# A change to a kernel

A Trainium2 kernel in raw Bass. Each change is traced through the code before it is run; then its result is given, and at the end why.

## The inputs

From the reference program:

~~~python
D_MODEL = 1024
BATCH = 1
SEQ = 2048
DEPTH = 1
D_MIX = D_MODEL
D_CONV = D_MIX // 2
CONV_KERNEL = 31
D_GLA_V = D_MIX - D_CONV
D_GLA_K = D_GLA_V // 2
GLA_HEADS = 4
HEAD_K = D_GLA_K // GLA_HEADS
HEAD_V = D_GLA_V // GLA_HEADS
GATE_RANK = 16
GATE_TAU = 16.0
CHUNK = 64
D_FF = ((8 * D_MODEL + 3 * 256 - 1) // (3 * 256)) * 256
D_IN = 2 * D_CONV + 2 * D_GLA_K + 2 * D_GLA_V + GATE_RANK
EPS = 1e-6
kernel_name = "hybrid_conv_gla_adaln_block"
_drawn_inputs = setup_inputs
def setup_inputs(seed: int = 0) -> dict:
    key = jax.random.key(seed)
    ks = jax.random.split(key, 20)
    f32 = jnp.float32
    def nrm(k, shape, scale):
        return jax.random.normal(k, shape, f32) * scale
    return {
        "x": nrm(ks[0], (BATCH, SEQ, D_MODEL), 1.0),
        "c": nrm(ks[1], (BATCH, D_MODEL), 1.0),
        "w_ada": nrm(ks[2], (DEPTH, D_MODEL, 6 * D_MODEL), D_MODEL ** -0.5),
        "b_ada": nrm(ks[3], (DEPTH, 6 * D_MODEL), 0.02),
        "g_mix": 1.0 + nrm(ks[4], (DEPTH, D_MODEL), 0.02),
        "w_in": nrm(ks[5], (DEPTH, D_MODEL, D_IN), D_MODEL ** -0.5),
        "conv_w": nrm(ks[6], (DEPTH, CONV_KERNEL, D_CONV), CONV_KERNEL ** -0.5),
        "conv_b": nrm(ks[7], (DEPTH, D_CONV), 0.02),
        "ln_g": 1.0 + nrm(ks[8], (DEPTH, D_CONV), 0.02),
        "ln_b": nrm(ks[9], (DEPTH, D_CONV), 0.02),
        "w_a2": nrm(ks[10], (DEPTH, GATE_RANK, D_GLA_K), GATE_RANK ** -0.5),
        "b_a2": nrm(ks[11], (DEPTH, D_GLA_K), 0.02),
        "gla_norm_g": 1.0 + nrm(ks[12], (DEPTH, HEAD_V), 0.02),
        "w_out": nrm(ks[13], (DEPTH, D_MIX, D_MODEL), D_MIX ** -0.5),
        "g_ffn": 1.0 + nrm(ks[14], (DEPTH, D_MODEL), 0.02),
        "w_ffn_in": nrm(ks[15], (DEPTH, D_MODEL, 2 * D_FF), D_MODEL ** -0.5),
        "w_ffn_out": nrm(ks[16], (DEPTH, D_FF, D_MODEL), D_FF ** -0.5),
        "w_ada_final": nrm(ks[17], (D_MODEL, 2 * D_MODEL), D_MODEL ** -0.5),
        "b_ada_final": nrm(ks[18], (2 * D_MODEL,), 0.02),
        "g_final": 1.0 + nrm(ks[19], (D_MODEL,), 0.02),
    }
def setup_inputs(seed=0):
    import zlib
    import numpy as np
    out = dict(_drawn_inputs(seed))
    spreads = {}
    factors = {'g_mix': 4.868,
     'conv_b': 48.919,
     'ln_g': 64.0,
     'ln_b': 64.0,
     'b_a2': 8.0,
     'gla_norm_g': 8.0,
     'g_ffn': 15.584,
     'g_final': 9.499,
     'b_ada_final': 3.147}
    for name, (base, spread) in spreads.items():
        noise = np.random.default_rng([zlib.crc32(name.encode()), seed]).standard_normal(out[name].shape)
        drawn = base * np.exp(spread * noise) if base else spread * noise
        out[name] = __import__('jax').numpy.asarray(drawn.astype(out[name].dtype))
    for name, factor in factors.items():
        out[name] = (out[name] * factor).astype(out[name].dtype)
    return out
~~~

## The kernel

This version passes the check below. Parts that the changes do not touch are left out, as marked.

~~~python
from contextlib import ExitStack
import numpy as np
import concourse.bass as bass
from concourse import mybir
ALU = mybir.AluOpType
ACT = mybir.ActivationFunctionType
F32 = mybir.dt.float32
F32R = mybir.dt.float32r
U8 = mybir.dt.uint8
P = 128
EPS = 1e-6
RING = 3
NT = 512
# ... lines 14 to 16 left out
class Line:
    def __init__(self, sem, names, ahead=0):
        self.sem, self.names, self.next, self.ahead = sem, list(names), 0, ahead
# ... lines 20 to 23 left out
    def done(self, instruction, name):
        assert self.names[self.next] == name, (self.names[self.next], name)
        self.next = (self.next + 1) % len(self.names)
        instruction.then_inc(self.sem, 1)
    def wait(self, engine, unit, name):
        engine.wait_ge(self.sem, self.value(unit, name))
# ... lines 30 to 40 left out
def block_kernel(nc, x, c, w_ada, b_ada, g_mix, w_in, conv_w, conv_b, ln_g, ln_b, w_a2, b_a2,
                 gla_norm_g, w_out, g_ffn, w_ffn_in, w_ffn_out, w_ada_final, b_ada_final, g_final,
                 identity, level_masks, out):
    T, D = x.shape[1], x.shape[2]
    KD = D // P
    TB = T // 2
    HB = TB // NT
    assert HB == 2
    G = T // NT
    TAPS, DC = conv_w.shape[1], conv_w.shape[2]
    CT = DC // P
# ... lines 52 to 61 left out
    PAD = TAPS - 1
# ... lines 63 to 70 left out
    out2 = out.rearrange("a t d -> (a t) d")
    wada = w_ada.rearrange("a k m -> (a k) m")
# ... lines 73 to 76 left out
    with ExitStack() as ctx:
        def sem(name):
            return ctx.enter_context(nc.semaphore(name))
# ... lines 80 to 82 left out
        def at(name, offset, shape, dtype=F32):
            return nc.alloc_sbuf_tensor_at(name, [P, *shape], dtype, offset=base + offset)
        KB = 1024
        ident = at("ident", 0, [P])
        ones = at("ones", 512, [P])
        pvec = at("pvec", 1024, [112])
        taps = at("taps", 1472, [TAPS * CT])
# ... lines 90 to 102 left out
        HA = WO + 36 * KB
        HB_ = HA + 64 * KB
        RO = HA + 128 * KB
# ... lines 106 to 110 left out
        m_raw = at("m_raw", RO, [4, KD * P])
# ... lines 112 to 121 left out
        PW = PAD + NT + 2
# ... lines 123 to 125 left out
        conv_a = conv_buffers("_a", RO + 26 * KB, RO + 26 * KB + 8 * PW)
# ... lines 127 to 151 left out
        y_hi = at("y_hi", HB_, [KD, TB], F32R)
        y_lo = at("y_lo", HB_ + 32 * KB, [KD, TB], F32R)
        h2_hi = at("h2_hi", HB_, [KD, TB], F32R)
        h2_lo = at("h2_lo", HB_ + 32 * KB, [KD, TB], F32R)
        xacc = at("xacc", RO, [KD, TB])
        def per_half(name, offsets, shape):
            return [at(f"{name}{b}", o, shape) for b, o in enumerate(offsets)]
        cin = per_half("cin", (HA + 36 * KB, HA), [HB, CT, NT])
        o_late = per_half("o_late", (HA, HA + 16 * KB), [VT, NT])
        og_late = per_half("og_late", (HA + 8 * KB, HA + 24 * KB), [VT, NT])
        o_early = at("o_early", HB_ + 48 * KB, [VT, TB])
        og_early = at("og_early", HB_ + 16 * KB, [VT, TB])
# ... lines 164 to 170 stand in the diff
        n_t = per_half("n_t", (HA + 40 * KB, HA + 4 * KB), [2, NT])
        n_rs = per_half("n_rs", (HA + 44 * KB, HA + 8 * KB), [TB])
        ssq = at("ssq", RO + 32 * KB, [NT])
        act_hi = at("act_hi", HA + 36 * KB, [2, TB], F32R)
        act_lo = at("act_lo", HA + 44 * KB, [2, TB], F32R)
        sil = at("sil", HA + 52 * KB, [2, NT])
        af = at("af", HA + 56 * KB, [2, NT])
        e_out = at("e_out", HA + 36 * KB, [2, D])
        e_sq = at("e_sq", HA + 52 * KB, [2, NT])
        e_rs = at("e_rs", HA + 56 * KB, [TB])
        banks = [ctx.enter_context(nc.psum_tensor(f"bank{b}", [P, NT], F32)) for b in range(RING)]
        side = ctx.enter_context(nc.psum_tensor("side", [P, 8 - RING, NT], F32))
        proj = nc.dram_tensor("proj", [NA, P, T], F32, kind="Internal").ap()
        convd = nc.dram_tensor("convd", [CT, P, T], F32, kind="Internal").ap()
# ... lines 185 to 205 left out
        def half(h):
            return slice(h * NT, (h + 1) * NT)
# ... lines 208 to 211 left out
        setup_p = Line(sem("setup_p"), ["rows", "taps"])
        setup_v = Line(sem("setup_v"), ["ones", "eps", "pvec", "taps", "mask", "pad"])
        setup_a = Line(sem("setup_a"), ["cact"])
        w_loaded = [sem(f"w_loaded{s}") for s in range(RING)]
        w_high = sem("w_high")
        w_low = sem("w_low")
# ... lines 218 to 224 stand in the diff
        gains_v = Line(sem("gains_v"), ["g1", "g2", "gf"])
        x_loaded = [sem(f"x_loaded{g}") for g in range(G)]
# ... lines 227 to 232 left out
        stored = [sem(f"stored{b}") for b in range(RING)]
        cv_loaded = sem("cv_loaded")
        cv_a = Line(sem("cv_a"), ["sig"])
        cv_v = Line(sem("cv_v"), ["u"] + [f"tap{k}" for k in range(TAPS)] + ["sum"], ahead=1)
        cv_stored = sem("cv_stored")
# ... lines 238 to 244 left out
                     + [f"{s}{l}" for l in L for s in ("qa", "qb", "k")]
                     + [f"pick{l}" for l in L] + ["pickd", "st0", "st1", "gain", "on"], ahead=1)
        gla_a = Line(sem("gla_a"), ["zb0", "zb1", "zabs", "zexp", "zln", "qb0", "qb1", "abs", "ecum",
                                    "kdec0", "kdec1", "exp", "vn", "kn", "sq", "ln", "rstd"])
        gla_p = Line(sem("gla_p"), ["z", "vn", "kn", "lev", "diag", "o", "state", "ss"], ahead=1)
        c_loaded = sem("c_loaded")
        o_loaded = sem("o_loaded")
        x2_loaded = [sem(f"x2_loaded{s}") for s in range(3)]
        ln_p = Line(sem("ln_p"), [f"mean{h}" for h in range(HB)] + [f"v{h}{j}" for h in range(HB) for j in range(CT)])
        ln_a = Line(sem("ln_a"), [f"q{j}-{h}" for h in range(HB) for j in range(CT)]
                    + [f"{s}{h}" for s in ("ln", "rstd") for h in range(HB)])
# ... lines 256 to 260 left out
        TT = TB // P
        xt_p = Line(sem("xt_p"), [f"t{t}" for t in range(TT)])
        xt_a = Line(sem("xt_a"), [f"t{t}" for t in range(TT)])
# ... lines 264 to 276 left out
        e_p = Line(sem("e_p"), [f"ss{h}{k}" for h in range(HB) for k in range(KD)] + [f"t{t}" for t in range(TT)])
        e_c = Line(sem("e_c"), [f"t{t}" for t in range(TT)])
        out_stored = [sem(f"out_stored{s}") for s in range(2)]
        NAG = NA * HB
        FI = FT // 2
        NC0, GC0 = 2 * NA, 2 * NAG
        NH, GH = KD * HB + 6 * FI, KD * HB + (4 * HB + OUTS) * FI
# ... lines 284 to 290 stand in the diff
            if isinstance(it, int) and it == 0:
                return h * RING + s
            return s * HB + h
        def a_order(it):
# ... lines 295 to 301 stand in the diff
            return Place(b * NAG, a_group(it, s, h), it, NAG // AI // RING)
        def a_tile(it, s):
            t = it * RING + (s - 1)
            if isinstance(it, int) and it * RING + s == 0:
                return AL, (AL - 1) * P + RANK
            return t, t * P
        def stat(b, h):
            return side[:, 3 + h] if b else banks[h][:]
        block = ctx.enter_context(nc.Block())
        @block.sync
        def _(sp):
            def load(place, source):
                sp.wait_ge(w_low, place.number + 1)
                sp.dma_start(w_raw[:, place.slot], source).then_inc(w_loaded[place.slot], 16)
            def mod_first(m):
                for q in range(4):
# ... lines 318 to 337 stand in the diff
                    tiles(sp, KD, lambda i, s: load(Place(n0 + h * KD, s, i, 1), wout[:, :, bass.ds((i * RING + s) * P, P)]))
                nf = n0 + SPLIT
                with sp.Fori(0, FI) as i:
                    for f in range(2):
                        for u in range(2):
                            load(Place(nf, 2 * f + u, i, 2), wfi[:, :, bass.ds(i * (2 * P) + (f * P + u * DF), P)])
                    for f in range(2):
                        load(Place(nf, 4 + f, i, 2),
                             wfo[bass.ds(i * (2 * P) + f * P, P), :].rearrange("p (k m) -> p k m", k=KD))
        @block.gpsimd
# ... lines 348 to 358 stand in the diff
                halo = PAD if h else 0
                for buf, t0 in ((bufs[0], CV), (bufs[1], CG)):
                    pool.dma_start(buf[:, PAD - halo:PAD + NT],
                                   proj[bass.ds(j + t0, 1), :, h * NT - halo:(h + 1) * NT]
                                   .rearrange("a p t -> p (a t)")).then_inc(cv_loaded, 16)
            def conv_store(bufs, unit, j, h):
                cv_v.wait(pool, unit, "sum")
                waited()
                pool.dma_start(convd[bass.ds(j, 1), :, h * NT:(h + 1) * NT].rearrange("a p t -> p (a t)"),
                               bufs[2][:]).then_inc(cv_stored, 16)
            def gla_load(n):
                gla_p.wait(pool, n - 1, "diag")
                gla_v.wait(pool, n - 1, f"k{L[-1]}")
                waited()
                tok = bass.ds(n * C, C)
                pool.dma_start(g_al[0:RANK, :], proj[AL, P - RANK:P, tok]).then_inc(g_loaded, 16)
                pool.dma_start(g_qk[:], proj[Q:Q + 2 * KT, :, tok].rearrange("a p t -> p a t")).then_inc(g_loaded, 16)
                pool.dma_start(g_vt[:], proj[V:V + VT, :, tok].rearrange("a p t -> p a t")).then_inc(g_loaded, 16)
            def gla_store(n):
                gla_v.wait(pool, n, "on")
                waited()
                pool.dma_start(od[:, :, bass.ds(n * C, C)].rearrange("a p t -> p a t"),
# ... lines 381 to 390 stand in the diff
                pool.dma_start(oin[b][h], od[:, :, tokens(b, h)].rearrange("a p t -> p a t")).then_inc(o_loaded, 16)
                pool.dma_start(ogin[b][h], proj[OG:OG + VT, :, tokens(b, h)].rearrange("a p t -> p a t")).then_inc(o_loaded, 16)
            def x_load(b, t):
# ... lines 394 to 409 stand in the diff
                    prep_p.wait(pool, 2, f"k{KD - 1}")
                pool.dma_start(xnat[g][:], x2[g * NT:(g + 1) * NT, :].rearrange("(t p) d -> p t d", p=P)).then_inc(x_loaded[g], 16)
            for s in range(RING):
                pool.wait_ge(stored[s], 16 + NAG // RING * 16)
            pool.wait_ge(product, NAG)
            gla_load(0)
# ... lines 416 to 436 stand in the diff
            pool.wait_ge(g_stored, 16 * (CH2 - 1))
            og_load(0, 0)
            gla_store(CH2 - 1)
            pool.wait_ge(g_stored, 16 * CH2)
            og_load(0, 1)
            for t in range(3, TT):
                x_load(0, t)
            og_v.wait(pool, 0, f"lo{HB - 1}")
            gla_load(CH2)
            n_p.wait(pool, 0, f"ss{HB - 1}")
            for h, loops in ((2, CT), (3, CT - 1)):
                with pool.Fori(0, loops) as j:
                    n, unit = j + (CH2 + (h - 2) * CT), j + h * CT
                    conv_load(conv_d, unit, j, h)
                    gla_load(n + 1)
                    conv_store(conv_d, unit, j, h)
                    gla_store(n)
            conv_load(conv_d, 4 * CT - 1, CT - 1, 3)
# ... lines 455 to 461 stand in the diff
                x_load(1, t)
            og_load(1, 1)
            results(0)
            for t in range(3, TT):
                x_load(1, t)
            results(1)
            for s in range(2):
                pool.wait_ge(out_stored[s], 16 * TT)
        @block.scalar
        def _(act):
            for line in (prep_a, staged, f_a):
                line.begin(act)
            for s in stored:
                act.sem_inc(s, 16)
            def high(place, used):
                act.wait_ge(w_loaded[place.slot], place.uses * 16 + 16)
                if used is not None:
                    act.wait_ge(product, used)
                act.activation(w_hi[:, place.slot], w_raw[:, place.slot], ACT.Copy).then_inc(w_high, 1)
            def prep_rstd(g):
                act.wait_ge(x_loaded[g], 16)
                for t in range(4):
                    prep_a.wait(act, g - 1 if t == 0 else g, "xn3" if t == 0 else f"sq{t - 1}")
                    prep_a.done(act.activation(p_junk[:], xnat[g][:, t], ACT.Square, accum_out=ssq4[:, t:t + 1]), f"sq{t}")
                prep_a.wait(act, g, "sq3")
                prep_a.done(act.activation(rstd4[:], ssq4[:], ACT.Ln, scale=1.0 / D, bias=eps[:]), "ln")
# ... lines 488 to 493 left out
            def prep_high(g, k0, k1):
# ... lines 495 to 500 left out
                if g == 2 and k0 == 0:
                    act.wait_ge(cv_stored, 16 * CT)
# ... lines 503 to 512 left out
            def sigmoid(bufs, unit, h):
                act.wait_ge(cv_loaded, unit * 32 + 32)
                part = slice(0 if h else PAD, PAD + NT)
                cv_a.done(act.activation(bufs[1][:, part], bufs[1][:, part], ACT.Sigmoid), "sig")
            def gla_gate(n):
# ... lines 518 to 530 left out
                gla_a.done(act.activation(g_ecum[:], g_ecum[:], ACT.Ln, bias=ones[:, 0:1]), "zln")
# ... lines 532 to 549 left out
            def gla_squares(n):
                gla_p.wait(act, n, "o")
                act.wait_ge(g_stored, n * 16)
                gla_a.done(act.activation(g_rs[:], side[:, 0], ACT.Square), "sq")
            def gla_rstd(n):
                gla_p.wait(act, n, "ss")
# ... lines 556 to 562 stand in the diff
                            prep_rstd(prep)
                        if n == PREP_AT[prep] - 1:
                            prep_rows(prep)
                        if n == PREP_AT[prep]:
                            prep_high(prep, 0, 4)
                        if n == PREP_AT[prep] + 1:
                            prep_high(prep, 4, KD)
                    if n == gla_slots(it)[0] and chunk is not None:
                        gla_gate(chunk)
                    if n == 0 and conv is not None and chunk is None:
                        sigmoid(conv_a, *conv)
                    p = a_place(b, it, s, h)
                    act.wait_ge(product, p.number + 1)
                    act.wait_ge(stored[p.slot], p.uses * 16 + 16)
                    staged.done(act.activation(stage[:, p.slot], banks[p.slot][:], ACT.Copy), "copy")
                    if h == HB - 1:
                        high(Place(b * NA + RING, s, it, 1), p.number + 1)
                    staged.wait(act, p.number, "copy")
                    act.dma_start(proj[bass.ds(a_tile(it, s)[0], 1), :, b * TB + h * NT:b * TB + (h + 1) * NT]
                                  .rearrange("a p t -> p (a t)"), stage[:, p.slot]).then_inc(stored[p.slot], 16)
# ... lines 583 to 590 stand in the diff
                            gla_squares(chunk)
                            gla_rstd(chunk)
            act.dma_start(ident[:], identity).then_inc(const_in, 16)
# ... lines 594 to 596 left out
            act.dma_start(rows[0:TAPS * CT, 1, :], conv_w.rearrange("a t (j p) -> (a t j) p", p=P)).then_inc(const_in, 16)
# ... lines 598 to 606 left out
            in_proj(0, 0, prep=1)
            in_proj(0, 1)
            with act.Fori(0, CT) as j:
# ... lines 610 to 627 stand in the diff
                for h in range(HB):
                    ln_a.wait(act, b, f"ln{h}")
                    ln_a.done(act.activation(ln_rs[b][:, half(h)], ln_rs[b][:, half(h)], ACT.Exp, scale=-0.5), f"rstd{h}")
# ... lines 631 to 636 left out
            def y_silu(b, h, j):
                y_v.wait(act, b, f"n{h}{j}")
                y_a.done(act.activation(cin[b][:, h, j], cin[b][:, h, j], ACT.Silu, scale=vec("ln_g", j),
                                        bias=vec("ln_b", j)), f"y{h}{j}")
            def y_high(b, h, j):
                y_a.wait(act, b, f"y{h}{j}")
                y_a.done(act.activation(y_hi[:, j, half(h)], cin[b][:, h, j], ACT.Copy), f"hi{h}{j}")
# ... lines 644 to 648 left out
            def norm_rstd(b, h):
                n_p.wait(act, b, f"ss{h}")
                n_a.done(act.activation(n_rs[b][:, half(h)], side[:, 4], ACT.Ln, scale=1.0 / D, bias=eps[:]), f"ln{h}")
# ... lines 652 to 692 left out
            def final_out(b, h):
                for t in range(h * NT // P, (h + 1) * NT // P):
                    e_p.wait(act, b, f"t{t}")
                    if b or t >= 2:
                        act.wait_ge(out_stored[t % 2], 16 * ((b * TT + t) // 2))
# ... lines 698 to 705 left out
            for b in range(2):
# ... lines 707 to 777 left out
                if b == 0:
                    for h in range(2, 4):
                        with act.Fori(0, CT) as j:
                            ffn(j + (h - 2) * CT, chunk=j + (CH2 + (h - 2) * CT), conv=(j + h * CT, h))
                    with act.Fori(0, FI - 1 - 2 * CT) as j:
                        ffn(j + 2 * CT)
                    ffn(FI - 1, next_y=True)
                else:
                    with act.Fori(0, FI - 1) as i:
# ... lines 787 to 790 left out
        def _(dve):
            dve.sem_inc(w_low, RING)
            for line in (mod_v, prep_v, cv_v, gla_v, res_v, f_v, f_o):
# ... lines 794 to 798 left out
            def mod_sum(m, acc=None):
                acc = m_acc if acc is None else acc
                for k in range(KD):
                    if isinstance(m, int) and m < 2:
# ... lines 803 to 809 stand in the diff
                    else:
                        mod_v.wait(dve, m, f"k{k - 1}")
                        ins = dve.scalar_tensor_tensor(acc[:], raw, cact[:, k:k + 1], acc[:], ALU.mult, ALU.add)
                    mod_v.done(ins, f"k{k}")
            def mod_vec(m):
                mod_p.wait(dve, m, "sum")
                vec_v.done(dve.tensor_tensor(modv[:, bass.ds(m * KD, KD)], side[:, 4, 0:KD],
                                             pvec[:, bass.ds(m * KD, KD)], ALU.add), "vec")
            def prep_low(g, k0, k1):
                for k in range(k0, k1):
# ... lines 820 to 822 left out
            def conv_in(bufs, unit, j, h):
                cv, cg = bufs[0:2]
                part = slice(0 if h else PAD, PAD + NT)
                dve.wait_ge(cv_loaded, unit * 32 + 32)
                cv_a.wait(dve, unit, "sig")
                cv_v.wait(dve, unit - 1, "sum")
                cv_v.done(dve.tensor_tensor(cv[:, part], cv[:, part], cg[:, part], ALU.mult), "u")
                dve.wait_ge(cv_stored, unit * 16)
            def conv_taps(first, count, bufs, unit, j, h):
                for k in range(first, min(first + count, TAPS)):
                    a, tap = bufs[2 + k % 2], taps[:, bass.ds(j + k * CT, 1)]
                    cv_v.wait(dve, unit, f"tap{k - 2}" if k >= 2 else "u")
                    if k == 0:
                        ins = dve.tensor_scalar(a[:], bufs[0][:, 0:NT], tap, pvec[:, bass.ds(j + col["conv_b"], 1)],
                                                ALU.mult, ALU.add)
                    elif k == 1:
                        ins = dve.tensor_scalar(a[:], bufs[0][:, 1:1 + NT], tap, None, ALU.mult)
                    else:
                        ins = dve.scalar_tensor_tensor(a[:], bufs[0][:, k:k + NT], tap, a[:], ALU.mult, ALU.add)
                    cv_v.done(ins, f"tap{k}")
            def conv_out(bufs, unit, j, h):
                cv_v.wait(dve, unit, f"tap{TAPS - 1}")
                cv_v.wait(dve, unit, f"tap{TAPS - 2}")
                cv_v.done(dve.tensor_tensor(bufs[2][:], bufs[2][:], bufs[3][:], ALU.add), "sum")
# ... lines 847 to 905 left out
            def gla_out(n):
# ... lines 907 to 909 left out
                                                        side[:, 1, f * DV:(f + 1) * DV], ALU.mult, ALU.add), f"st{f}")
                gla_a.wait(dve, n, "rstd")
# ... lines 912 to 921 stand in the diff
                        gla_zero()
                        g_zero.wait(dve, 0, "one")
# ... lines 924 to 956 stand in the diff
            setup_v.done(dve.tensor_copy(pvec[:, 0:ncol], side[:, 0, 0:ncol]), "pvec")
            setup_p.wait(dve, 0, "taps")
            setup_v.done(dve.tensor_copy(taps[:], side[:, 1, 0:TAPS * CT]), "taps")
            setup_a.wait(dve, 0, "cact")
            mod_sum(0, m_acc)
            mod_sum(1, m_acc1)
            for s in range(RING):
                low(Place(0, s, 0, 1))
            mod_vec(0)
            mod_vec(1)
            vec_v.wait(dve, 1, "vec")
            gains_v.done(dve.scalar_tensor_tensor(gain1[:], modv[:, KD:2 * KD], 1.0,
                                                  pvec[:, col["g_mix"]:col["g_mix"] + KD], ALU.add, ALU.mult), "g1")
# ... lines 970 to 981 stand in the diff
                                                  pvec[:, col["g_ffn"]:col["g_ffn"] + KD], ALU.add, ALU.mult), "g2")
# ... lines 983 to 995 stand in the diff
                                                           ALU.mult, ALU.add), f"d{h}{j}")
            def normed(b, h, j):
                ln_a.wait(dve, b, f"rstd{h}")
                ln_v.wait(dve, b, f"d{h}{j}")
                y_v.done(dve.tensor_tensor(cin[b][:, h, j], cin[b][:, h, j], ln_rs[b][:, half(h)], ALU.mult), f"n{h}{j}")
            def y_low(b, h, j):
                y_a.wait(dve, b, f"hi{h}{j}")
                y_v.done(dve.tensor_tensor(y_lo[:, j, half(h)], cin[b][:, h, j], y_hi[:, j, half(h)].bitcast(F32),
# ... lines 1004 to 1152 left out
        def _(pe):
# ... lines 1154 to 1164 left out
            def mod_add(m, acc=None):
                acc = m_acc if acc is None else acc
                mod_v.wait(pe, m, f"k{KD - 1}")
# ... lines 1168 to 1228 left out
            def in_proj(b, it, chunk=None, prep=None, mods=()):
                for n, (s, h) in enumerate(a_order(it)):
                    if prep is not None:
                        if n == PREP_AT[prep]:
                            prep_turn(prep, 0, 4)
                        if n == PREP_AT[prep] + 1:
                            prep_turn(prep, 4, KD)
                    if h == 0:
                        low_made(Place(b * NA, s, it, 1))
                    first = isinstance(it, int) and it == 0 and s == 0
                    if chunk is not None and n == gla_slots(it)[0]:
                        gla_z(chunk)
                    p = a_place(b, it, s, h)
                    staged.wait(pe, p.number - RING, "copy")
                    parts(banks[p.slot][:], [(w_hi[:, s, k], w_lo[:, s, k], h_hi[b][:, k, half(h)], h_lo[b][:, k, half(h)])
                                             for k in range(KD)],
                          (lambda k: prep_v.wait(pe, 2 * b + h, f"lo{k}")) if first else None).then_inc(product, 1)
                    if chunk is not None:
                        if n == gla_slots(it)[1]:
                            gla_turn(chunk)
                        if n == gla_slots(it)[2]:
                            gla_scores(chunk)
                        if n == gla_slots(it)[3]:
                            gla_apply(chunk)
                            gla_norm(chunk)
                    if mods and n == 4:
                        mod_add(mods[0])
            pe.wait_ge(const_in, 16 * (1 + len(names) + 2))
            setup_p.done(pe.transpose(side[:, 0, 0:ncol], rows[0:ncol, 0, :], ident[0:ncol, 0:ncol]), "rows")
            setup_p.done(pe.transpose(side[:, 1, 0:TAPS * CT], rows[0:TAPS * CT, 1, :],
                                      ident[0:TAPS * CT, 0:TAPS * CT]), "taps")
            setup_v.wait(pe, 0, "taps")
# ... lines 1261 to 1264 left out
            in_proj(0, 0, prep=1, mods=(2,))
            in_proj(0, 1, mods=(3,))
            with pe.Fori(0, CT) as j:
                in_proj(0, j + 2, mods=(j + 4,))
            in_proj(0, AI - 1, prep=2)
            in_proj(1, 0, prep=3, chunk=0)
# ... lines 1271 to 1278 stand in the diff
            def variance(b, h):
# ... lines 1280 to 1286 stand in the diff
                if t >= 2:
                    xt_a.wait(pe, b, f"t{t - 2}")
# ... lines 1289 to 1292 left out
            def norm_sum(b, h):
# ... lines 1294 to 1296 left out
                n_p.done(pe.matmul(side[:, 4], ones[:], ssq[:], start=True, stop=True), f"ss{h}")
            def final_sums(b):
                for h in range(HB):
                    if h:
                        e_a.wait(pe, b, "ln0")
                    for k in range(KD):
                        e_a.wait(pe, b, f"sq{h}{k}")
                        e_p.done(pe.matmul(side[:, 4], ones[:], e_sq[:, k % 2], start=(k == 0), stop=(k == KD - 1)),
                                 f"ss{h}{k}")
            def final_turn(b, h):
                for t in range(h * NT // P, (h + 1) * NT // P):
                    e_a.wait(pe, b, f"b{KD - 1}-{h}")
                    if t >= 2:
                        e_c.wait(pe, b, f"t{t - 2}")
# ... lines 1311 to 1322 left out
            for b in range(2):
# ... lines 1324 to 1326 left out
                for h in range(HB):
# ... lines 1328 to 1332 left out
                    for s in range(KD):
# ... lines 1334 to 1350 left out
                        if idx == 2:
                            if b:
                                e_c.wait(pe, 0, f"t{TT - 1}")
# ... lines 1354 to 1362 left out
                def ffn(i, chunk=None, next_y=False):
                    it = i + b * FI
# ... lines 1365 to 1368 left out
                    for f in range(2):
                        for h in range(HB):
                            x_ = f * HB + h
                            u = i * PAIRS + (b * FI * PAIRS + x_)
                            for up in range(2):
# ... lines 1374 to 1377 left out
                                if 2 * x_ + up < RING:
                                    f_o.wait(pe, it - 1, f"o{OUTS - RING + 2 * x_ + up}")
# ... lines 1380 to 1399 left out
                    for q in range(OUTS):
# ... lines 1401 to 1408 left out
                        else:
                            f_o.wait(pe, it, f"o{q - RING}")
# ... lines 1411 to 1455 left out
~~~

## The check

Each version is built for the chip and then run in the instruction-level simulator with its race detector on. The run must end, and the outputs must be finite and agree with the reference within bounds. A version can fail by a data race, a semaphore race, a deadlock, NaN or inf, wrong values, a read of memory that it has not written, or a refusal by the build. The simulator fills memory that was never written with NaN and refuses most reads of bytes that still belong to an earlier tile.

## Change 1, to the kernel above

~~~diff
--- before.py
+++ after.py
@@ -164,7 +164,7 @@
         oin = [[o_early[:, :, NT:TB], o_late[0][:]], [o_late[1][:], o_late[1][:]]]
         ogin = [[og_early[:, :, NT:TB], og_late[0][:]], [og_late[1][:], og_late[1][:]]]
         ln_rs = per_half("ln_rs", (HB_ + 44 * KB, HA + 32 * KB), [TB])
-        ln_sq = at("ln_sq", RO + 32 * KB, [2, NT])
+        ln_sq = per_half("ln_sq", (RO, RO + 32 * KB), [2, NT])
         xin = [[at(f"xin{b}{t}", HA + o * KB, [D]) for t, o in enumerate(places)]
                for b, places in enumerate(((52, 56, 60), (44, 48, 60)))]
         c_sq = per_half("c_sq", (HA + 36 * KB, HA), [2, NT])
@@ -218,7 +218,7 @@
         product = sem("product")
         SHIFTED = ["t0"] + [f"{s}{k - d}" for k in range(1, KD) for s, d in (("t", 0), ("lo", 1))] + [f"lo{KD - 1}"]
         m_first_loaded = [[sem(f"m_first_loaded{m}{q}") for q in range(4)] for m in range(2)]
-        m2_loaded = [sem(f"m2_loaded{s}") for s in range(4)]
+        m_loaded = [sem(f"m_loaded{s}") for s in range(4)]
         mod_v = Line(sem("mod_v"), [f"k{k}" for k in range(KD)], ahead=1)
         vec_v = Line(sem("vec_v"), ["vec"])
         mod_p = Line(sem("mod_p"), ["sum"])
@@ -284,7 +284,6 @@
         PAIRS = 2 * HB
         AI = NA // RING
         CH2 = CHUNKS // 2
-        A_T0, A_T1 = 10, 8
         D_T0 = 8
         SPLIT = KD * HB
         def a_group(it, s, h):
@@ -295,7 +294,7 @@
             if isinstance(it, int) and it == 0:
                 return [(s, h) for h in range(HB) for s in range(RING)]
             return [(s, h) for s in range(RING) for h in range(HB)]
-        PREP_AT = {1: 2, 2: 4, 3: 2}
+        PREP_AT = {1: 2, 2: 2, 3: 2}
         def gla_slots(it):
             return (3, 4, 5, 5) if isinstance(it, int) and it == 0 else (0, 2, 3, 5)
         def a_place(b, it, s, h):
@@ -318,20 +317,30 @@
                     sp.dma_start(m_first[m][:, 2 * q:2 * q + 2],
                                  wada[2 * q * P:(2 * q + 2) * P, m * D:(m + 1) * D].rearrange("(k p) d -> p k d", p=P)
                                  ).then_inc(m_first_loaded[m][q], 16)
-            def in_proj(b, it):
+            def in_proj(b, it, m=None, source=None):
                 for s in range(RING):
+                    if m is not None and s == 2:
+                        mod_rows(m, source, 0, 4)
                     load(Place(b * NA, s, it, 1), win[:, :, bass.ds(a_tile(it, s)[1], P)])
+                if m is not None:
+                    mod_rows(m, source, 4, KD)
+            def mod_rows(m, source, k0, k1):
+                for k in range(k0, k1):
+                    mod_v.wait(sp, m if k >= 4 else m - 1, f"k{k - 4 if k >= 4 else k + 4}")
+                    sp.dma_start(m_raw[:, k % 4], source[k * P:(k + 1) * P, :]).then_inc(m_loaded[k % 4], 16)
             sp.wait_ge(const_in, 16 * (1 + len(names) + 2))
             mod_first(0)
             sp.dma_start(xnat[0][:], x2[0:NT, :].rearrange("(t p) d -> p t d", p=P)).then_inc(x_loaded[0], 16)
             mod_first(1)
             in_proj(0, 0)
             sp.dma_start(xnat[1][:], x2[NT:2 * NT, :].rearrange("(t p) d -> p t d", p=P)).then_inc(x_loaded[1], 16)
-            for b in range(2):
-                if b:
-                    in_proj(b, 0)
-                with sp.Fori(0, AI - 1) as j:
-                    in_proj(b, j + 1)
+            with sp.Fori(0, 4) as j:
+                in_proj(0, j + 1, j + 2, wada[:, bass.ds(j * D + 2 * D, D)])
+            with sp.Fori(0, AI - 5) as j:
+                in_proj(0, j + 5, j + 6, w_ada_final[:, bass.ds(j * D, D)])
+            in_proj(1, 0)
+            with sp.Fori(0, AI - 1) as j:
+                in_proj(1, j + 1)
             for b in range(2):
                 n0 = NC0 + b * NH
                 for h in range(HB):
@@ -348,11 +357,6 @@
         def _(pool):
             def waited():
                 pool.sem_inc(pool_steps, 1)
-            def mod_rows(m, source):
-                for k in range(KD):
-                    mod_v.wait(pool, m if k >= 4 else m - 1, f"k{k - 4 if k >= 4 else k + 4}")
-                    waited()
-                    pool.dma_start(m_raw[:, k % 4], source[k * P:(k + 1) * P, :]).then_inc(m2_loaded[k % 4], 16)
             def conv_load(bufs, unit, j, h):
                 cv_v.wait(pool, unit - 1, "sum")
                 waited()
@@ -381,10 +385,9 @@
                                g_rs[:].rearrange("p (h t) -> p h t", h=HEADS)).then_inc(g_stored, 16)
             def tokens(b, h):
                 return slice(b * TB + h * NT, b * TB + (h + 1) * NT)
-            def cin_load(b):
-                pool.wait_ge(cv_stored, 16 * 2 * CT * (b + 1))
-                for h in range(HB):
-                    pool.dma_start(cin[b][:, h], convd[:, :, tokens(b, h)].rearrange("a p t -> p a t")).then_inc(c_loaded, 16)
+            def cin_load(b, h):
+                pool.wait_ge(cv_stored, 16 * CT * (2 * b + h + 1))
+                pool.dma_start(cin[b][:, h], convd[:, :, tokens(b, h)].rearrange("a p t -> p a t")).then_inc(c_loaded, 16)
             def og_load(b, h):
                 if b and h:
                     og_v.wait(pool, b, f"lo{h - 1}")
@@ -394,16 +397,15 @@
                 if t >= 3:
                     xt_p.wait(pool, b, f"t{t - 3}")
                 pool.dma_start(xin[b][t % 3][:], x2[b * TB + t * P:b * TB + (t + 1) * P, :]).then_inc(x2_loaded[t % 3], 16)
-            for m in range(2, 4):
-                mod_rows(m, wada[:, m * D:(m + 1) * D])
-            for part, source in ((0, wada[:, 4 * D:6 * D]), (1, w_ada_final)):
-                with pool.Fori(0, 2) as j:
-                    unit = j + 2 * part
-                    for s in range(RING):
-                        pool.wait_ge(stored[s], j * (2 * 16) + (16 + (part * 2 + 2) * 2 * 16))
-                    conv_load(conv_a, unit, unit, 0)
-                    mod_rows(unit + 4, source[:, bass.ds(j * D, D)])
-                    conv_store(conv_a, unit, unit, 0)
+            def results(b):
+                for t in range(TT):
+                    e_c.wait(pool, b, f"t{t}")
+                    pool.dma_start(out2[b * TB + t * P:b * TB + (t + 1) * P, :], e_out[:, t % 2]).then_inc(out_stored[t % 2], 16)
+            with pool.Fori(0, CT) as j:
+                for s in range(RING):
+                    pool.wait_ge(stored[s], j * 32 + (16 + 2 * 32))
+                conv_load(conv_a, j, j, 0)
+                conv_store(conv_a, j, j, 0)
             mod_v.wait(pool, 7, f"k{KD - 1}")
             for g in range(2, 4):
                 if g == 3:
@@ -416,21 +418,22 @@
             gla_load(1)
             gla_store(0)
             prep_v.wait(pool, 3, f"lo{KD - 1}")
-            with pool.Fori(0, CT) as j:
-                conv_load(conv_a, j + CT, j, 1)
-                gla_load(j + 2)
-                conv_store(conv_a, j + CT, j, 1)
-                gla_store(j + 1)
-            cin_load(0)
+            cin_load(0, 0)
             for t in range(3):
                 x_load(0, t)
-            with pool.Fori(0, AI - 1 - CT) as j:
-                gla_load(j + (CT + 2))
-                gla_store(j + (CT + 1))
-            def results(b):
-                for t in range(TT):
-                    e_c.wait(pool, b, f"t{t}")
-                    pool.dma_start(out2[b * TB + t * P:b * TB + (t + 1) * P, :], e_out[:, t % 2]).then_inc(out_stored[t % 2], 16)
+            with pool.Fori(0, CT // 2) as j:
+                n, tile = j * 3 + 1, j * 2
+                conv_load(conv_a, tile + CT, tile, 1)
+                gla_load(n + 1)
+                gla_store(n)
+                conv_store(conv_a, tile + CT, tile, 1)
+                conv_load(conv_a, tile + (CT + 1), tile + 1, 1)
+                gla_load(n + 2)
+                gla_store(n + 1)
+                gla_load(n + 3)
+                conv_store(conv_a, tile + (CT + 1), tile + 1, 1)
+                gla_store(n + 2)
+            cin_load(0, 1)
             pool.wait_ge(product, 2 * NAG)
             for s in range(RING):
                 pool.wait_ge(stored[s], 16 + 2 * NAG // RING * 16)
@@ -455,7 +458,8 @@
             conv_store(conv_d, 4 * CT - 1, CT - 1, 3)
             gla_store(CHUNKS - 1)
             pool.wait_ge(g_stored, 16 * CHUNKS)
-            cin_load(1)
+            for h in range(HB):
+                cin_load(1, h)
             og_load(1, 0)
             pool.wait_ge(product, GC0 + GH)
             for t in range(3):
@@ -556,7 +560,7 @@
                 gla_a.done(act.activation(g_rs[:], side[:, 2], ACT.Ln, scale=1.0 / (DV * HEAD_K), bias=eps[:]), "ln")
                 gla_a.wait(act, n, "ln")
                 gla_a.done(act.activation(g_rs[:], g_rs[:], ACT.Exp, scale=-0.5), "rstd")
-            def in_proj(b, it, chunk=None, conv=None, prep=None):
+            def in_proj(b, it, chunk=None, conv=None, prep=None, late=False):
                 for n, (s, h) in enumerate(a_order(it)):
                     if prep is not None:
                         if n == PREP_AT[prep] - 2:
@@ -583,8 +587,8 @@
                     if chunk is not None:
                         if n == gla_slots(it)[0]:
                             gla_decays(chunk)
-                            if conv is not None:
-                                sigmoid(conv_a, *conv)
+                        if n == (4 if late else 0) and conv is not None:
+                            sigmoid(conv_a, *conv)
                         if n == gla_slots(it)[1]:
                             gla_turned(chunk)
                         if n == gla_slots(it)[3]:
@@ -610,18 +614,18 @@
                 in_proj(0, j + 2, conv=(j, 0))
             in_proj(0, AI - 1, prep=2)
             in_proj(1, 0, prep=3, chunk=0)
-            with act.Fori(0, CT) as j:
-                in_proj(1, j + 1, chunk=j + 1, conv=(j + CT, 1))
-            with act.Fori(0, AI - 1 - CT) as j:
-                in_proj(1, j + (CT + 1), chunk=j + (CT + 1))
+            with act.Fori(0, CT // 2) as j:
+                n, unit = j * 3 + 1, j * 2 + CT
+                in_proj(1, n, chunk=n, conv=(unit, 1))
+                in_proj(1, n + 1, chunk=n + 1, conv=(unit + 1, 1), late=True)
+                in_proj(1, n + 2, chunk=n + 2)
             def ln_stat(b):
-                act.wait_ge(c_loaded, 32 * b + 32)
                 for h in range(HB):
                     for j in range(CT):
                         ln_v.wait(act, b, f"d{h}{j}")
                         if h or j >= 2:
                             ln_p.wait(act, b, f"v{h}{j - 2}" if j >= 2 else f"v{h - 1}{CT - 2 + j}")
-                        ln_a.done(act.activation(ln_sq[:, j % 2], cin[b][:, h, j], ACT.Square), f"q{j}-{h}")
+                        ln_a.done(act.activation(ln_sq[b][:, j % 2], cin[b][:, h, j], ACT.Square), f"q{j}-{h}")
                 for h in range(HB):
                     ln_p.wait(act, b, f"v{h}{CT - 1}")
                     ln_a.done(act.activation(ln_rs[b][:, half(h)], stat(b, h), ACT.Ln, scale=1.0 / DC, bias=eps[:]), f"ln{h}")
@@ -803,7 +807,7 @@
                         dve.wait_ge(m_first_loaded[m][k // 2], 16)
                         raw = m_first[m][:, k]
                     else:
-                        dve.wait_ge(m2_loaded[k % 4], (m - 2) * 32 + 16 * (k // 4 + 1))
+                        dve.wait_ge(m_loaded[k % 4], (m - 2) * 32 + 16 * (k // 4 + 1))
                         raw = m_raw[:, k % 4]
                     if k == 0:
                         ins = dve.tensor_scalar(acc[:], raw, cact[:, 0:1], None, ALU.mult)
@@ -912,10 +916,10 @@
                 gla_v.done(dve.tensor_scalar(g_rs[:], g_rs[:], vec("gla_g"), HEAD_K ** -0.5, ALU.mult, ALU.mult), "gain")
                 gla_v.wait(dve, n, "gain")
                 gla_v.done(dve.tensor_tensor(g_rs[:], side[:, 0], g_rs[:], ALU.mult), "on")
-            def in_proj(b, it, chunk=None, conv=None, prep=None, mods=()):
+            def in_proj(b, it, chunk=None, taps=(None, None, None), prep=None, mod_block=None):
+                first = isinstance(it, int) and it == 0
                 if prep is not None and prep != 2:
                     prep_low(prep, 0, KD)
-                first = isinstance(it, int) and it == 0
                 if chunk is not None:
                     if first:
                         dve.wait_ge(product, NAG)
@@ -924,33 +928,41 @@
                     gla_cum(chunk)
                     if first:
                         gla_levels(chunk)
-                if conv:
-                    conv_in(conv_a, *conv)
-                    conv_taps(0, A_T0, conv_a, *conv)
-                if mods and not conv:
-                    mod_sum(mods[0])
+                if mod_block is not None:
+                    mod_sum(mod_block)
+                if chunk is not None and taps[0]:
+                    taps[0]()
                 low(Place(b * NA + RING, 0, it, 1))
-                if mods and conv:
-                    mod_sum(mods[0])
+                if chunk is None and taps[0]:
+                    taps[0]()
                 if chunk is not None and not first:
                     gla_levels(chunk)
-                if conv:
-                    conv_taps(A_T0, A_T1, conv_a, *conv)
                 if prep == 2:
                     prep_low(prep, 0, 4)
                 low(Place(b * NA + RING, 1, it, 1))
                 if prep == 2:
                     prep_low(prep, 4, KD)
-                if mods:
-                    mod_vec(mods[-1])
+                if taps[1] and chunk is None:
+                    taps[1]()
+                if mod_block is not None:
+                    mod_vec(mod_block)
                 if chunk is not None:
                     gla_picks(chunk)
-                if conv:
-                    conv_taps(A_T0 + A_T1, TAPS, conv_a, *conv)
-                    conv_out(conv_a, *conv)
+                    if taps[1]:
+                        taps[1]()
                 low(Place(b * NA + RING, 2, it, 1))
                 if chunk is not None:
                     gla_out(chunk)
+                if taps[2]:
+                    taps[2]()
+            def conv_part(first, count, unit, j, h):
+                def run():
+                    if first == 0:
+                        conv_in(conv_a, unit, j, h)
+                    conv_taps(first, count, conv_a, unit, j, h)
+                    if first + count >= TAPS:
+                        conv_out(conv_a, unit, j, h)
+                return run
             setup_v.done(dve.memset(ones[:], 1.0), "ones")
             setup_v.done(dve.memset(eps[:], EPS), "eps")
             setup_p.wait(dve, 0, "rows")
@@ -970,12 +982,13 @@
             dve.wait_ge(mask_in, 16)
             setup_v.done(dve.tensor_copy(g_mask[:], mask_f[:]), "mask")
             prep_low(0, 0, KD)
-            in_proj(0, 0, prep=1, mods=(2,))
+            in_proj(0, 0, prep=1, mod_block=2)
             prep_v.wait(dve, 1, f"lo{KD - 1}")
             setup_v.done(dve.memset(conv_a[0][:, 0:PAD], 0.0), "pad")
-            in_proj(0, 1, mods=(3,))
+            in_proj(0, 1, mod_block=3)
             with dve.Fori(0, CT) as j:
-                in_proj(0, j + 2, conv=(j, j, 0), mods=(j + 4,))
+                in_proj(0, j + 2, mod_block=j + 4, taps=(conv_part(0, 14, j, j, 0), conv_part(14, 8, j, j, 0),
+                                                         conv_part(22, TAPS, j, j, 0)))
             in_proj(0, AI - 1, prep=2)
             vec_v.wait(dve, 7, "vec")
             gains_v.done(dve.scalar_tensor_tensor(gain2[:], modv[:, 4 * KD:5 * KD], 1.0,
@@ -983,13 +996,17 @@
             gains_v.done(dve.scalar_tensor_tensor(gainf[:], modv[:, 7 * KD:8 * KD], 1.0,
                                                   pvec[:, col["g_fin"]:col["g_fin"] + KD], ALU.add, ALU.mult), "gf")
             in_proj(1, 0, prep=3, chunk=0)
-            with dve.Fori(0, CT) as j:
-                in_proj(1, j + 1, chunk=j + 1, conv=(j + CT, j, 1))
-            with dve.Fori(0, AI - 1 - CT) as j:
-                in_proj(1, j + (CT + 1), chunk=j + (CT + 1))
+            with dve.Fori(0, CT // 2) as j:
+                n, u, tile = j * 3 + 1, j * 2 + CT, j * 2
+                in_proj(1, n, chunk=n, taps=(conv_part(0, 8, u, tile, 1), conv_part(8, 8, u, tile, 1),
+                                             conv_part(16, 4, u, tile, 1)))
+                in_proj(1, n + 1, chunk=n + 1, taps=(conv_part(20, 11, u, tile, 1), None,
+                                                     conv_part(0, 10, u + 1, tile + 1, 1)))
+                in_proj(1, n + 2, chunk=n + 2, taps=(conv_part(10, 8, u + 1, tile + 1, 1),
+                                                     conv_part(18, 13, u + 1, tile + 1, 1), None))
             def centre(b):
-                dve.wait_ge(c_loaded, 32 * b + 32)
                 for h in range(HB):
+                    dve.wait_ge(c_loaded, 32 * b + 16 * h + 16)
                     ln_p.wait(dve, b, f"mean{h}")
                     for j in range(CT):
                         ln_v.done(dve.scalar_tensor_tensor(cin[b][:, h, j], stat(b, h), -1.0 / DC, cin[b][:, h, j],
@@ -1271,8 +1288,8 @@
             with pe.Fori(0, AI - 1) as j:
                 in_proj(1, j + 1, chunk=j + 1)
             def means(b):
-                pe.wait_ge(c_loaded, 32 * b + 32)
                 for h in range(HB):
+                    pe.wait_ge(c_loaded, 32 * b + 16 * h + 16)
                     for j in range(CT):
                         mm = pe.matmul(stat(b, h), ones[:], cin[b][:, h, j], start=(j == 0), stop=(j == CT - 1))
                     ln_p.done(mm, f"mean{h}")
@@ -1280,7 +1297,7 @@
                 ln_v.wait(pe, b, f"d{h}{CT - 1}")
                 for j in range(CT):
                     ln_a.wait(pe, b, f"q{j}-{h}")
-                    ln_p.done(pe.matmul(stat(b, h), ones[:], ln_sq[:, j % 2], start=(j == 0), stop=(j == CT - 1)),
+                    ln_p.done(pe.matmul(stat(b, h), ones[:], ln_sq[b][:, j % 2], start=(j == 0), stop=(j == CT - 1)),
                               f"v{h}{j}")
             def turn(b, t):
                 pe.wait_ge(x2_loaded[t % 3], 16 * (b * ((TT - t % 3 + 2) // 3) + t // 3 + 1))
~~~

### Trace

1. Hunks in order.
   - `ln_sq` becomes two buffers, at RO and RO+32K.
   - `m2_loaded` is renamed `m_loaded`.
   - `A_T0/A_T1` go, and `PREP_AT[2]` becomes 2.
   - SP takes over `mod_rows`, inside `in_proj`.
   - Pool loses `mod_rows`. `cin_load` is split per half, its conv loop is merged, and its chunk loop becomes 2 trips of 3.
   - Activation gets `late` for the sigmoid, the same 2x3 loop, and no `c_loaded` wait.
   - Vector gets `taps` closures and `mod_block`.
   - `centre` and `means` wait on `c_loaded` per half.

2. Do the mod rows cover all blocks? D_IN = 2576, so NA = 21 and AI = 7. SP's `Fori(0, 4)` gives it 1..4, m 2..5, columns 2D..5D. `Fori(0, AI - 5)` is 2 trips: it 5, 6, m 6, 7, from `w_ada_final`. Vector uses `mod_block` 2 at it 0, 3 at it 1, and 4..7 at it 2..5. The match is exact, and `(m - 2) * 32` still starts at m = 2.

3. Can SP and Vector lock each other over those rows?
   - Block it+2 is summed in Vector `in_proj(0, it)` before its first `low`. Its rows come from SP `in_proj(0, it + 1)`.
   - Rows 4..7 follow the s = 2 load, number 3(it+1)+2, which waits `w_low` for 3it+6.
   - The initial increment is 3, so that needs 3it+3 lows. Three come from setup, and the rest from Vector iterations before it.
   - For it = 0 the target is 6, and setup alone gives it. For it = 5 it is 21: 3 + 3 + 15, also earlier work.
   - Rows 4..7 then wait `k0..k3` of the same block, which need only rows 0..3, issued before the s = 2 load.
   - No cycle. Slot reuse is guarded by `mod_v.wait`: Vector read the slot only after its load finished.

4. Pool's merged conv loop waits `j * 32 + (16 + 2 * 32)`: 80 at j = 0, 176 at j = 3. The old form gave 80 for unit 0, and 32 + 16 + 128 = 176 for unit 3. Unchanged.

5. `PREP_AT[2] = 2`: Activation now runs `prep_high(2, 0, 4)` at n = 2 and `prep_high(2, 4, KD)` at n = 3. The second comes before `high` for s = 1, also at n = 3 and after the copy. Vector runs low 0, `prep_low(0..4)`, low 1, `prep_low(4..8)`.
   - Low 1 needs that `high`. If `prep_high` of k = 6 needed lo4, a cycle would close; if it reaches back four, lo0..lo3 suffice.
   - The bodies of `prep_high`, `prep_low` and `prep_turn` are left out, so this stays possible but is not shown.
   - The `cv_stored` wait of 16*CT at g = 2 is met by stores that need only it 5.

6. Chunk loop: j = 0 gives n = 1, 2, 3 with units 4, 5; j = 1 gives n = 4, 5, 6 with units 6, 7.
   - Tap ranges for the even unit are 0-7, 8-15, 16-19, 20-30; for the odd unit 0-9, 10-17, 18-30. The names stay in line order, and `first + count >= TAPS` calls `conv_out` once per unit.
   - The parameter `taps` hides the tensor only inside `in_proj`; `conv_taps` still sees the tensor.
   - Pool, trip 0: load 4, gla_load 2, gla_store 1, store 4, load 5, gla_load 3, gla_store 2, gla_load 4, store 5, gla_store 3.
   - Store 4 needs the sum at the start of Vector it 2. Load 5 follows, and Activation's late sigmoid at n = 4 of it 2 waits 5*32+32 = 192. Vector needs it only after `gla_out(2)`.
   - Unit 5's `cv_stored` wait of 80 is met by store 4. gla_load(4) needs only chunk 3's levels. Store 5 needs the sum in it 3.
   - Trip 1 is the same, with gla_load reaching 7 as before. No cycle is found.

7. Earlier `cin_load(0, 0)` and `x_load(0, 0..2)`: cin[0] half 0 is HA+36K..44K, and xin is at 52K, 56K and 60K. Pool has passed `product >= NAG` and prep 3's last low. The other users of HA are in left-out allocations; the printed ones show no clash. The source is `convd` tokens 0..511, written by stores 0..3, and the wait `16 * CT * 1` covers them. Each store was waited for before the next unit, so that count is sound.

8. `ln_sq[0]` takes 4 KB at RO, over m_raw (last read at block 7, long before) and over xacc's k = 0 row. Whether variance precedes the turns on the PE queue is in left-out calls. Nothing shown is broken.

9. `c_loaded`: one semaphore for four transfers.
   - Pool runs, for b = 1, `for h in range(HB): cin_load(1, h)`. The first call waits `cv_stored` 192 and the second 256. Both are already met, since stores through unit 15 must finish for 256.
   - If the second wait did hold Pool back, it would still not wait for the first load to land.
   - PE then waits `32 * b + 16 * h + 16` = 48 for half 0, from a base of 32.
   - The Trainium skill's DMA page says a DMA's 16 increments come from engines that finish independently. Two transfers in flight on one semaphore can fill the count before the first has landed.
   - So 48 can be reached with, say, 10 from half 0 and 6 from half 1, and `means` may read cin[1] half 0 early.

10. Does some edge order half 1 after half 0's completion? Between the two calls Pool waits only on `cv_stored`; nothing there waits on `c_loaded`. For b = 0 the chunk loop lies between `cin_load(0, 0)` and `cin_load(0, 1)`, but none of its waits is on `c_loaded` either. PE's first `c_loaded` wait comes after all its `in_proj` calls. Elapsed time alone separates the pair, so the wait for 16 is equally open.

11. Before the change the readers waited `32 * b + 32`, the total of both halves, which no mixture can fake. Other printed streams hold one load per semaphore (`x2_loaded[t % 3]`, `m_first_loaded[m][q]`, `m_loaded[k % 4]`), or a wait orders successive transfers. `centre` repeats the partial wait.

12. Weighing: the partial `c_loaded` waits are open on the printed lines, for both b. The deadlock in step 5 rests on unseen bodies, and the `ln_sq[0]` overlap on unseen call order; both rank lower. Stale data would be the consequence, but the detector should object first to a wait that increments of two loads can satisfy. Forecast: a semaphore race on `c_loaded`, at the half-0 waits.

Verdict before the run: it fails with a semaphore race (chance of passing: 13 in 100).

### Result

The version failed with a semaphore race.

~~~text
SemaphoreRace: PE (I-10887) waits for semaphore $150 c_loaded >= 48, which can be met by Pool (I-1179) (incremented it to 48) and also by Pool (I-1181) (incremented it to 64): on hardware the wait may pass after either.
~~~

## Trying a fix

Step 9 found it: `means(1)` makes PE wait for `c_loaded` 48, and Pool's I-1179 (to 48, half 0) and I-1181 (to 64, half 1) are both in flight. The second load must follow the first's completion; one wait in `cin_load` orders this for both `b` and all readers.

~~~diff
--- before.py
+++ after.py
@@ -388,4 +388,5 @@
             def cin_load(b, h):
                 pool.wait_ge(cv_stored, 16 * CT * (2 * b + h + 1))
+                pool.wait_ge(c_loaded, 32 * b + 16 * h)
                 pool.dma_start(cin[b][:, h], convd[:, :, tokens(b, h)].rearrange("a p t -> p a t")).then_inc(c_loaded, 16)
             def og_load(b, h):
~~~

Before each load Pool now waits for 0, 16, 32 or 48, the total of its own earlier loads, so no deadlock arises. Every increment that a reader's wait leaves out comes after those it counts, in `means` and `centre` alike. What remains is a fault hidden so far, in what runs after the wait at which the check stopped. Passing is likely. Chance of passing: 83 in 100.

The patched version passed the check.

The pass confirms that waiting for the first load removes the race, in the simulator and not on a chip. This cures the fault but orders more than the readers need, and for `b = 1` gives up the overlap of the two `cin_load` transfers; the per-half waits stay. "The second load must follow the first's completion" is too strong: a semaphore per half would also do. The doubt about `ln_sq[0]` over `xacc` was a guess at left-out lines, which the pass answers.

## Why change 1 failed

The deciding rule is in the Trainium skill's DMA page: the 16 increments of a DMA come from engines that finish independently, so a partial target over two DMAs in flight can be met by a mixture. Before the change both halves shared the semaphore too, but the readers waited `32 * b + 32`, the total of both. A chip could be harmed: that page reports stale reads on trn2 from this pattern.

The trace in hindsight. The forecast was right about the semaphore race. Step 9 decided it, with the right pair and count.

Step 10 is false in "equally open". On PE the wait for 16 comes before the wait that the checker stopped at. Likely the waits of the chunk loop order the b = 0 pair. Step 12 repeats it in "for both b".

Step 11 is false in "hold one load per semaphore" if it is read of every stream: `conv_load` puts two on `cv_loaded` and `gla_load` three on `g_loaded`, with no wait between. The printed readers of `cv_loaded` wait for the total of both.

Step 6 is false in "needs only chunk 3's levels": `gla_load` also waits for `"diag"`.

Step 9 gives no ground for "Both are already met": that stores through unit 15 must finish for 256 does not show that they have. The race does not depend on it, as the step's next sentence notes.

Steps 5 and 8 leaned on left-out lines; the patched version keeps both places, so the check clears those doubts, for the simulator only.

To carry over. When a change splits a wait for the total of several DMAs into waits per piece, check whether the pieces can be in flight together on one semaphore. If they can, a partial count does not say which piece has landed.
